# A change to a kernel

A Trainium2 kernel in raw Bass. Each change is traced through the code before it is run; then its result is given, and at the end why.

## The inputs

From the reference program:

~~~python
D_MODEL = 1024
BATCH = 1
SEQ = 256
DEPTH = 2
DN_HEADS = 8
DN_DK = 128
DN_DV = 128
DN_CONV = 4
DN_CHUNK = 64
SB_HEADS = 8
SB_DH = 64
SB_BLOCK = 128
D_FF = 3584
N_EXPERTS = 8
TOP_K = 2
MOE_BLOCK = 128
EPS = 1e-6
N_DENSE = (DEPTH + 1) // 2
N_MOE = DEPTH // 2
N_BRANCH = 2
DN_QK = DN_HEADS * DN_DK
DN_V = DN_HEADS * DN_DV
SB_W = SB_HEADS * SB_DH
_WIDTHS = (2 * DN_QK + DN_V, DN_V, DN_HEADS, DN_HEADS, SB_W, SB_W, SB_W, N_BRANCH * D_MODEL)
IN_COLS = sum(_WIDTHS)
SPLIT_AT = tuple(int(s) for s in np.cumsum(_WIDTHS)[:-1])
DEPTH_2 = 1
N_MEM = 256
SSD_D_INNER = D_MODEL
SSD_HEAD_DIM = 64
SSD_HEADS = SSD_D_INNER // SSD_HEAD_DIM
SSD_GROUPS = 4
SSD_HEADS_PER_GROUP = SSD_HEADS // SSD_GROUPS
SSD_STATE = 128
SSD_CONV = 4
SSD_CHUNK = 128
SSD_CONV_DIM = SSD_D_INNER + 2 * SSD_GROUPS * SSD_STATE
DIL_PAIRS = ((128, 1), (512, 4), (2048, 16))
DIL_HEADS_PER_GROUP = 4
DIL_HEAD_DIM = 64
DIL_HEADS = len(DIL_PAIRS) * DIL_HEADS_PER_GROUP
MEM_HEADS = 4
OFF_Z = 0
def setup_inputs(seed=0):
    out = dict(first_inputs(seed))
    for name, value in second_inputs(seed + 1).items():
        if name != "x":
            out[name + "_2"] = value
    return out
def setup_inputs(seed=0):
    import zlib
    import numpy as np
    out = dict(_drawn_inputs(seed))
    spreads = {}
    factors = {'dn_out_norm': 2.702,
     'router_b': 3.534,
     'dil_q_norm_w_2': 5.625,
     'dil_k_norm_w_2': 4.982,
     'mem_norm_w_2': 5.187,
     'mem_q_norm_w_2': 7.384,
     'mem_k_norm_w_2': 6.007,
     'ssd_conv_b_2': 8.0,
     'ssd_d_2': 8.0,
     'ssd_norm_w_2': 5.355,
     'norm_ffn_w_2': 3.814}
    for name, (base, spread) in spreads.items():
        noise = np.random.default_rng([zlib.crc32(name.encode()), seed]).standard_normal(out[name].shape)
        drawn = base * np.exp(spread * noise) if base else spread * noise
        out[name] = __import__('jax').numpy.asarray(drawn.astype(out[name].dtype))
    for name, factor in factors.items():
        out[name] = (out[name] * factor).astype(out[name].dtype)
    return out
~~~

## The kernel

This version passes the check below. Parts that the changes do not touch are left out, as marked.

~~~python
from contextlib import ExitStack
import numpy as np
import concourse.bass as bass
from concourse import mybir
F32 = mybir.dt.float32
U32 = mybir.dt.uint32
I32 = mybir.dt.int32
ALU = mybir.AluOpType
ACT = mybir.ActivationFunctionType
AX = mybir.AxisListType
P = 128
T = 256
TT = T // P
D = 1024
KC = D // P
EPS = 1e-6
NEG = -1.0e30
R = 3
SLOT = 4096
NSIG = 24
L = 2
# ... lines 22 to 43 left out
NK = 128
TOPK = 16
def constants():
# ... lines 47 to 49 left out
    cols = {
# ... lines 51 to 75 left out
    for n, v in cols.items():
# ... lines 77 to 104 left out
class Kern:
    def __init__(self, nc, ctx, a):
        self.nc, self.ctx, self.a = nc, ctx, a
        self.banks = [[ctx.enter_context(nc.semaphore(f"stage{p}_signal{i}")) for i in range(NSIG)] for p in range(2)]
        self.stage_no = 0
        self.loaded = [ctx.enter_context(nc.semaphore(f"weights_loaded{s}")) for s in range(R)]
        self.used = ctx.enter_context(nc.semaphore("weights_used"))
# ... lines 112 to 114 left out
        self.ps = ctx.enter_context(nc.psum_tensor("psum_all", [P, 8, 512], F32))
        self.issued = 0
    def sb(self, name, shape, dt=F32, ctx=None):
        return (ctx or self.ctx).enter_context(self.nc.sbuf_tensor(name, shape, dt))
    def add_group(self, name, n, loads, each=1):
        g0 = len(self.value)
        self.start[name] = g0
        self.groups.append((name, g0, n, loads, each))
        for g in range(g0, g0 + n):
            self.slot_count[g % R] += 16 * each
            self.value.append(self.slot_count[g % R])
    def load_value(self, g, it=0, each=1):
        return self.value[g] + it * (16 * each)
    def issue(self, sp, upto):
        upto = min(upto, len(self.value))
        for name, g0, n, loads, each in self.groups:
            lo, hi = max(self.issued, g0), min(upto, g0 + n)
            if lo >= hi:
                continue
            def one(q, it, g0=g0, loads=loads):
                g = g0 + q
                wait = it * R + (g - R + 1)
                if not isinstance(wait, int) or wait > 0:
                    sp.wait_ge(self.used, wait)
                for dst, src in loads(q, it, self.ring[:, g % R]):
                    sp.dma_start(dst, src).then_inc(self.loaded[g % R], 16)
            i = lo - g0
            end = hi - g0
# ... lines 143 to 155 left out
    def stage(self, name):
        return Stage(self, name)
class Stage:
    def __init__(self, k, name):
        self.k, self.name = k, name
    def __enter__(self):
        k = self.k
        self.ctx = ExitStack()
        self.sems = iter(k.banks[k.stage_no % 2])
        self.block = self.ctx.enter_context(k.nc.Block())
# ... lines 166 to 169 left out
    def signals(self, n):
        return [next(self.sems) for _ in range(n)]
    def clear_last(self, pool):
        for s in self.cleared:
            pool.sem_clear(s)
    def __exit__(self, *e):
        return self.ctx.__exit__(*e)
def over_rounds(eng, n, body):
# ... lines 178 to 183 left out
        for it in range(full):
# ... lines 185 to 190 left out
def linear(k, group, n, h, dest, blk0, each=1, ahead=R):
    g0 = k.start[group]
    with k.stage(group) as st:
        block = st.block
        psum_free, copied = st.signals(2)
        @block.gpsimd
        def _(pool):
            st.clear_last(pool)
        @block.sync
        def _(sp):
            k.issue(sp, g0 + n + ahead)
        @block.tensor
        def _(pe):
            def panel(q, it):
                s = (g0 + q) % R
                pe.wait_ge(k.loaded[s], k.load_value(g0 + q, it, each))
                pe.wait_ge(psum_free, it * R + (q + 1))
                w = k.ring[:, s].rearrange("p (c n) -> p c n", c=KC)
# ... lines 209 to 212 left out
                mm.then_inc(k.used, 1)
            over_rounds(pe, n, panel)
        @block.scalar
        def _(act):
            act.sem_inc(psum_free, R)
            def panel(q, it):
                s = (g0 + q) % R
                act.wait_ge(k.used, it * R + (g0 + q + 1))
                src = k.ps[:, 2 * s:2 * s + 2, :].rearrange("p b (j t) -> p (b j) t", j=2)
                act.activation(dest[:, bass.ds(it * (4 * R) + (blk0 + 4 * q), 4)], src, ACT.Copy).then_inc(psum_free, 1)
            over_rounds(act, n, panel)
# ... lines 224 to 227 left out
def place_rows(ps, rows, p0=0):
    return ps[p0:p0 + rows, :, :].rearrange("p b (j t) -> p (b j) t", j=2)
PARAMS = [
    (0, 0, 48, "ada_b0", "ada_b", 0), (0, 48, 8, "norm_mix0", "norm_mix", 0), (0, 56, 8, "norm_ffn0", "norm_ffn", 0),
    (0, 64, 1, "out_norm0", "dn_out_norm", 0), (0, 65, 8, "c", "c", 0), (0, 73, 8, "final_norm", "final_norm", None),
    (1, 0, 48, "ada_b1", "ada_b", 1), (1, 48, 8, "norm_mix1", "norm_mix", 1), (1, 56, 8, "norm_ffn1", "norm_ffn", 1),
# ... lines 234 to 240 left out
def prologue(k):
    a = k.a
    with ExitStack() as ctx:
# ... lines 244 to 246 left out
        with k.stage("prologue") as st:
            block = st.block
            in_tables, in_rows, in_x, rows_zero, turned, moved, exp_a = st.signals(7)
            n_rows = [0]
            @block.gpsimd
            def _(pool):
                pool.memset(rows[:], 0.0).then_inc(rows_zero, 1)
            @block.sync
            def _(sp):
                sp.dma_start(k.tables[:], a["table_main"]).then_inc(in_tables, 16)
                sp.dma_start(xrow[:], a["x"][0].rearrange("(i p) d -> p i d", p=P)).then_inc(in_x, 16)
                k.issue(sp, R)
# ... lines 259 to 262 left out
                for tile, r0, n, name, src, layer in PARAMS:
                    v = a[src] if layer is None else a[src][layer]
                    v = v.rearrange("j (b p) -> (j b) p", p=P) if len(v.shape) == 2 else v.rearrange("(b p) -> b p", p=P)
                    load(rows[r0:r0 + n, tile, :], v)
                    k.col_at[name] = (tile, r0)
# ... lines 268 to 270 left out
                for r, src in ((82, "mem_q_norm_w_2"), (85, "mem_k_norm_w_2")):
                    for i, (c0, w0, n) in enumerate(((0, 0, 128), (0, 128, 64), (64, 0, 64), (0, 64, 128))):
                        row = r + (0, 1, 1, 2)[i]
                        load(rows[row:row + 1, 4, c0:c0 + n], a[src][:, w0:w0 + n])
                load(skip[:], a["ssd_d_2"].to_broadcast([P, SSH]))
                k.col_at.update(dil_q=(4, 80), dil_k=(4, 81), mem_q=(4, 82), mem_k=(4, 85), ssd_d=(4, 88))
                for l in range(L):
# ... lines 278 to 285 left out
                sp.wait_ge(in_rows, n_rows[0])
            @block.tensor
            def _(pe):
                pe.wait_ge(in_tables, 16)
                pe.wait_ge(in_x, 16)
                for c in range(KC):
                    for i in range(TT):
                        mm = pe.transpose(half(k.ps, c)[:, i * P:(i + 1) * P], xrow[:, i, c * P:(c + 1) * P], k.ident)
                mm.then_inc(turned, 1)
                pe.wait_ge(in_rows, n_rows[0])
                for i in range(NPT):
                    mm = pe.transpose(k.ps[:, 4 + i // 4, (i % 4) * P:(i % 4 + 1) * P], rows[:, i, :], k.ident)
                mm.then_inc(turned, 1)
            @block.scalar
            def _(act):
                act.wait_ge(turned, 1)
                act.activation(k.xT[:], place_rows(k.ps, P)[:, 0:KC], ACT.Copy).then_inc(moved, 1)
                act.wait_ge(turned, 2)
                act.activation(k.cols[:, 0:4], k.ps[:, 4, :].rearrange("p (i r) -> p i r", i=4), ACT.Copy).then_inc(moved, 1)
                act.activation(k.cols[:, 4:5], k.ps[:, 5:6, 0:P], ACT.Copy).then_inc(moved, 1)
                act.wait_ge(moved, 3)
                act.activation(k.c_act[:], k.col("c", 0, 8), ACT.Silu).then_inc(moved, 1)
                act.wait_ge(in_rows, n_rows[0])
                for e in range(2):
                    act.activation(k.cols[64 * e:64 * e + 64, 4, 88:96],
                                   skip[64 * e:64 * e + 64].rearrange("p (b e) -> p e b", e=2)[:, e], ACT.Copy).then_inc(moved, 1)
                for n, i in ((DNH, 0), (DNH, 2), (SSH, 4)):
                    act.activation(k.nega[0:n, i:i + 1], k.hp[0:n, i:i + 1], ACT.Exp).then_inc(exp_a, 1)
            @block.vector
            def _(dve):
                dve.wait_ge(exp_a, 3)
                for n, i in ((DNH, 0), (DNH, 2), (SSH, 4)):
                    ins = dve.tensor_scalar(k.nega[0:n, i:i + 1], k.nega[0:n, i:i + 1], -1.0, None, ALU.mult)
                ins.then_inc(moved, 1)
# ... lines 320 to 363 stand in the diff
        rs = k.sb(f"rs_{name}", [P, T], ctx=ctx)
        with k.stage(name) as st:
            block = st.block
            squared, summed, mean, root, chain, done = st.signals(6)
            @block.gpsimd
            def _(pool):
                st.clear_last(pool)
            @block.scalar
            def _(act):
                for c in range(0, KC, 2):
                    act.activation(sq[:, c:c + 2], src[:, c:c + 2], ACT.Square).then_inc(squared, 1)
                act.wait_ge(mean, 1)
                act.activation(rs[:], rs[:], ACT.Sqrt).then_inc(root, 1)
            @block.tensor
            def _(pe):
                for c in range(KC):
                    pe.wait_ge(squared, c // 2 + 1)
                    mm = pe.matmul(half(k.ps, 0), k.ones, sq[:, c], start=(c == 0), stop=(c == KC - 1))
                mm.then_inc(summed, 1)
            @block.vector
            def _(dve):
                link = Chain(dve, chain)
                dve.wait_ge(summed, 1)
                dve.tensor_scalar(rs[:], half(k.ps, 0), 1.0 / D, EPS, ALU.mult, ALU.add).then_inc(mean, 1)
                dve.wait_ge(root, 1)
                link(dve.reciprocal(rs[:], rs[:]))
                link(dve.tensor_tensor(out[:], src[:], row_bc(rs[:], KC), ALU.mult))
                for c in range(KC):
                    if shift is None:
                        dve.tensor_scalar(out[:, c], out[:, c], scale[:, c:c + 1], None, ALU.mult).then_inc(done, 1)
                    else:
                        dve.tensor_scalar(out[:, c], out[:, c], scale[:, c:c + 1], shift[:, c:c + 1],
                                          ALU.mult, ALU.add).then_inc(done, 1)
def head_gates(k, name, w, n, ia, cols_g, rows_g, cols_b=None, rows_b=None, whole=False, out_b=None, keep=None):
    with ExitStack() as ctx:
# ... lines 399 to 403 left out
        with k.stage(name) as st:
            block = st.block
            projected, biased, act_chain, logged, dve_chain, sums, turned, turned_out, spread, moved, has_beta = st.signals(11)
# ... lines 407 to 411 left out
            def _(pool):
                st.clear_last(pool)
# ... lines 414 to 438 left out
            def _(dve):
# ... lines 440 to 442 left out
                dve.tensor_scalar(z[0:n], half(k.ps, 0)[0:n], k.hp[0:n, ia + 1:ia + 2], None, ALU.add).then_inc(biased, 1)
                dve.wait_ge(logged, 1)
                link(dve.scalar_tensor_tensor(sp_[0:n], z[0:n], 0.0, sp_[0:n], ALU.max, ALU.add))
                link(dve.tensor_scalar(z[0:n], sp_[0:n], k.nega[0:n, ia:ia + 1], None, ALU.mult))
                if whole:
                    dve.tensor_tensor_scan(g[0:n], one[0:n], z[0:n], 0.0, ALU.mult, ALU.add).then_inc(sums, 1)
                else:
                    for i in range(TT):
                        ts = slice(i * P, (i + 1) * P)
                        ins = dve.tensor_tensor_scan(g[0:n, ts], one[0:n, ts], z[0:n, ts], 0.0, ALU.mult, ALU.add)
                    ins.then_inc(sums, 1)
                dve.wait_ge(turned, 1)
                for m, (_, cols, _) in enumerate(made):
                    dve.tensor_copy(cols[:], k.ps[:, 2, 2 * m * n:(2 * m + 2) * n].rearrange("p (i h) -> p i h", i=TT)).then_inc(turned_out, 1)
            @block.scalar
            def _(act):
# ... lines 459 to 467 left out
                for m, (_, rows) in enumerate(rowed):
                    for hh in range(0, n, 4):
                        act.wait_ge(spread, done + 1)
                        act.activation(rows[:, hh:hh + 4], place_rows(k.ps, P)[:, 8 + 4 * (done % 2):12 + 4 * (done % 2)], ACT.Copy).then_inc(moved, 1)
                        done += 1
def conv_silu(k, name, blk0, n, conv, bias=None):
    with ExitStack() as ctx:
        tmp = k.sb(f"tmp_{name}", [P, 2, T], ctx=ctx)
        with k.stage(name) as st:
            block = st.block
            tmp_free, step, tmp_ready = st.signals(3)
            tile, r0 = k.col_at[conv]
            @block.gpsimd
            def _(pool):
                st.clear_last(pool)
            @block.vector
            def _(dve):
                with dve.Fori(0, n // 2) as it:
                    for q in range(2):
                        x = k.proj[:, bass.ds(it * 2 + (blk0 + q), 1)]
                        y = tmp[:, q:q + 1]
                        def tap(j, q=q, it=it):
                            return k.cols[:, tile, bass.ds(it * 2 + (r0 + j * n + q), 1)]
                        dve.wait_ge(tmp_free, it * 2 + (q + 1))
                        dve.tensor_scalar(y, x, tap(3), None, ALU.mult).then_inc(step, 1)
                        for s in range(1, 4):
                            dve.wait_ge(step, it * 6 + (3 * q + s))
                            dve.scalar_tensor_tensor(y[:, :, s:T], x[:, :, 0:T - s], tap(3 - s), y[:, :, s:T],
                                                     ALU.mult, ALU.add).then_inc(step if s < 3 else tmp_ready, 1)
            @block.scalar
            def _(act):
                act.sem_inc(tmp_free, 2)
                with act.Fori(0, n // 2) as it:
                    for q in range(2):
                        act.wait_ge(tmp_ready, it * 2 + (q + 1))
                        b = 0.0 if bias is None else k.cols[:, k.col_at[bias][0], bass.ds(it * 2 + (k.col_at[bias][1] + q), 1)]
                        act.activation(k.proj[:, bass.ds(it * 2 + (blk0 + q), 1)], tmp[:, q:q + 1], ACT.Silu, bias=b).then_inc(tmp_free, 1)
def unit_rows(k, name, specs, ones):
    with ExitStack() as ctx:
        sq = k.sb(f"sq_{name}", [P, 8, T], ctx=ctx)
        with k.stage(name) as st:
            block = st.block
            squared, summed, mean, root, chain, done = st.signals(6)
            @block.gpsimd
            def _(pool):
                st.clear_last(pool)
            @block.scalar
            def _(act):
                for i, (b0, n, factor, eps, w) in enumerate(specs):
                    if i:
                        act.wait_ge(done, i)
                    act.activation(sq[:, 0:n], k.proj[:, b0:b0 + n], ACT.Square).then_inc(squared, 1)
                    act.wait_ge(mean, i + 1)
                    act.activation(sq[:, 0:n], sq[:, 0:n], ACT.Sqrt).then_inc(root, 1)
            @block.tensor
            def _(pe):
                for i, (b0, n, factor, eps, w) in enumerate(specs):
                    pe.wait_ge(squared, i + 1)
                    for c in range(0, n, 2):
                        mm = pe.matmul(k.ps[:, c // 2, :], ones, sq[:, c:c + 2], start=True, stop=True)
                    mm.then_inc(summed, 1)
            @block.vector
            def _(dve):
                link = Chain(dve, chain)
                for i, (b0, n, factor, eps, w) in enumerate(specs):
                    dve.wait_ge(summed, i + 1)
                    dve.tensor_scalar(sq[:, 0:n], place_rows(k.ps, P)[:, 0:n], factor, eps, ALU.mult, ALU.add).then_inc(mean, 1)
# ... lines 535 to 541 left out
def delta_rule(k, l):
    H = DNH
    SYS = [(c, hh) for c in range(TT) for hh in (0, 4)]
    with ExitStack() as ctx:
# ... lines 546 to 551 left out
        unit_rows(k, f"delta_unit{l}", [(Q0, 8, float(P), EPS * P, None), (K0, 8, 1.0, EPS, None)], k.ones)
# ... lines 553 to 561 left out
        with k.stage(f"delta_products{l}") as st:
            block = st.block
            turned, taken, multiplied, spread, decayed, chain, facs, facs_e, in_level, ends = st.signals(10)
            @block.gpsimd
            def _(pool):
                st.clear_last(pool)
            @block.sync
            def _(sp):
                sp.dma_start(level[:], k.a["table_level"].rearrange("p (n t) -> p n t", n=7)).then_inc(in_level, 16)
                sp.wait_ge(in_level, 16)
# ... lines 572 to 587 left out
            def _(dve):
# ... lines 589 to 592 left out
                for g, (c, hh) in enumerate(SYS):
                    for e in range(4):
                        dve.scalar_tensor_tensor(decay[:, g, e], grow[:, hh + e, c * P:(c + 1) * P], gcol[:, c, hh + e:hh + e + 1],
                                                 k.neg_le, ALU.subtract, ALU.add).then_inc(spread, 1)
# ... lines 597 to 615 left out
            def _(act):
                act.wait_ge(facs, 1)
                for c in range(2):
                    act.activation(fac[:, c], fac[:, c], ACT.Exp).then_inc(facs_e, 1)
                for g in range(4):
                    act.wait_ge(spread, 4 * g + 4)
                    act.activation(decay[:, g], decay[:, g], ACT.Exp).then_inc(decayed, 1)
                act.activation(grow[:, :, P:T], grow[:, :, P:T], ACT.Exp).then_inc(ends, 1)
        mt = k.proj[:, V0:V0 + 8].rearrange("p b (j t) -> p (b j) t", j=2).rearrange("p (g e) t -> p g e t", g=4)
        px = k.proj[:, K0:K0 + 8].rearrange("p b (j t) -> p (b j) t", j=2).rearrange("p (g e) t -> p g e t", g=4)
        with k.stage(f"delta_inverse{l}") as st:
# ... lines 627 to 631 left out
            def _(pool):
                st.clear_last(pool)
# ... lines 634 to 685 left out
            def _(act):
                for n in range(28):
                    act.wait_ge(right, n + 1)
                    if n >= 4:
                        act.wait_ge(both, n - 4 + 1)
                    act.activation(px[:, n % 4], bank(n % 2), ACT.Copy).then_inc(copied, 1)
# ... lines 692 to 694 left out
        with k.stage(f"delta_outputs{l}") as st:
# ... lines 696 to 700 left out
            def _(pool):
                st.clear_last(pool)
# ... lines 703 to 725 left out
            def _(act):
                act.wait_ge(first, 1)
                act.activation(v0[:, 0], banks(0), ACT.Copy).then_inc(first_out, 1)
                act.wait_ge(first, 2)
                act.activation(nw, banks(2), ACT.Copy, scale=-1.0).then_inc(first_out, 1)
                act.wait_ge(second, 1)
                act.activation(s1, banks(4), ACT.Copy).then_inc(second_out, 1)
                act.wait_ge(third, 1)
                act.activation(v0[:, 1], banks(0), ACT.Copy).then_inc(third_out, 1)
                act.wait_ge(second, 2)
                act.activation(o4[:, :, :, 0:P], banks(6), ACT.Copy).then_inc(second_out, 1)
                act.wait_ge(fourth, 1)
                act.activation(o4[:, :, :, P:T], banks(2), ACT.Copy).then_inc(third_out, 1)
    with ExitStack() as ctx:
        sq = k.sb(f"sq_out{l}", [P, 8, T], ctx=ctx)
        with k.stage(f"delta_norm{l}") as st:
# ... lines 742 to 745 left out
            def _(pool):
                st.clear_last(pool)
            @block.scalar
            def _(act):
                act.activation(sq[:], k.o[:, 0:8], ACT.Square).then_inc(squared, 1)
                act.activation(z, z, ACT.Silu).then_inc(squared, 1)
                act.wait_ge(mean, 1)
                act.activation(sq[:], sq[:], ACT.Sqrt).then_inc(root, 1)
            @block.tensor
            def _(pe):
                pe.wait_ge(squared, 1)
                for c in range(4):
                    mm = pe.matmul(k.ps[:, c, :], k.ones, sq[:, 2 * c:2 * c + 2], start=True, stop=True)
                mm.then_inc(summed, 1)
            @block.vector
            def _(dve):
                link = Chain(dve, chain)
                dve.wait_ge(summed, 1)
                dve.tensor_scalar(sq[:], place_rows(k.ps, P)[:, 0:8], 1.0 / P, EPS, ALU.mult, ALU.add).then_inc(mean, 1)
# ... lines 765 to 770 left out
def to_tokens(k, name, blk0, n, out):
    with k.stage(name) as st:
        turned, moved = st.signals(2)
        block = st.block
        @block.gpsimd
        def _(pool):
            st.clear_last(pool)
        @block.tensor
        def _(pe):
            for b in range(n):
                for i in range(TT):
                    mm = pe.transpose(place_rows(k.ps, P)[:, b, i * P:(i + 1) * P], k.proj[:, blk0 + b, i * P:(i + 1) * P], k.ident)
                mm.then_inc(turned, 1)
        @block.scalar
        def _(act):
            act.wait_ge(turned, n)
            for i in range(TT):
                act.activation(out[:, i].rearrange("p (b d) -> p b d", b=n), place_rows(k.ps, P)[:, 0:n, i * P:(i + 1) * P], ACT.Copy).then_inc(moved, 1)
def stick_breaking(k, l):
    W = T + P
    with ExitStack() as ctx:
# ... lines 792 to 796 left out
        with k.stage(f"sb_heads{l}") as st:
            block = st.block
            scored, z_ready, act_chain, logged, dve_chain, summed_in, summed, shifted, attn, out_ready, out_taken = st.signals(11)
            H = SBH
# ... lines 801 to 803 left out
            def _(pool):
                st.clear_last(pool)
            @block.tensor
            def _(pe):
# ... lines 808 to 822 left out
                def mix(h):
# ... lines 824 to 826 left out
                    r0 = 64 * (h % 2)
# ... lines 828 to 838 left out
            def _(dve):
# ... lines 840 to 848 left out
                def third(h):
# ... lines 850 to 852 left out
                    dve.tensor_tensor(diag(zz), diag(zz), row_bc(k.neg_lt, 2), ALU.add).then_inc(shifted, 1)
# ... lines 854 to 861 left out
            def _(act):
# ... lines 863 to 876 left out
                def take(b):
                    act.wait_ge(out_ready, 2 * b + 2)
                    act.activation(k.o[:, 8 + b], k.ps[:, 4 + b % 2, 0:T], ACT.Copy).then_inc(out_taken, 1)
# ... lines 880 to 886 left out
def branches(k, name, parts, gates, wout, gate):
    n_all = sum(len(p) for p, _ in parts) + 2
    first = parts[0][0][0][0]
    with ExitStack() as ctx:
        merged = k.sb(f"merged_{name}", [P, KC, T], ctx=ctx)
        tmp = k.sb(f"tmp_{name}", [P, KC, T], ctx=ctx)
        with k.stage(name) as st:
# ... lines 894 to 896 left out
            def _(pool):
                st.clear_last(pool)
            @block.sync
            def _(sp):
                k.issue(sp, first + n_all + R)
# ... lines 902 to 904 left out
            def _(act):
                for i in range(len(parts)):
                    act.activation(gate_of(i), gate_of(i), ACT.Sigmoid).then_inc(opened, 1)
# ... lines 908 to 910 left out
            def _(pe):
                for i, (panels, src0) in enumerate(parts):
# ... lines 913 to 915 left out
                    if wide:
                        total = sum(p[1] for p in panels)
                        if total > 4 or len(panels) > 1:
                            for g, kb in panels:
                                pe.wait_ge(k.loaded[g % R], k.value[g])
                        else:
                            pe.wait_ge(k.loaded[panels[0][0] % R], k.value[panels[0][0]])
# ... lines 923 to 930 left out
                        mm.then_inc(k.used, len(panels))
                    else:
                        for m, (g, _) in enumerate(panels):
                            pe.wait_ge(k.loaded[g % R], k.value[g])
# ... lines 935 to 939 left out
                            mm.then_inc(k.used, 1)
                pe.wait_ge(taken, len(parts))
                for m in range(2):
                    g = wout + m
                    pe.wait_ge(k.loaded[g % R], k.value[g])
# ... lines 945 to 949 left out
                    mm.then_inc(k.used, 1)
            @block.vector
            def _(dve):
                link = Chain(dve, chain)
                n_used = first
                for i, (panels, _) in enumerate(parts):
                    n_used += len(panels)
                    dve.wait_ge(k.used, n_used)
# ... lines 958 to 961 left out
                    else:
                        dve.wait_ge(taken, i)
                        link(dve.tensor_tensor(tmp[:], ps, gate_of(i), ALU.mult))
                        dve.tensor_tensor(merged[:], merged[:], tmp[:], ALU.add).then_inc(taken, 1)
                for j in range(KC):
                    dve.wait_ge(k.used, n_used + 1 + j // 4)
# ... lines 968 to 972 left out
def swiglu(k, group, experts, gate, weight=None):
    g0 = k.start[group]
    F = FF // 512
    with ExitStack() as ctx:
# ... lines 977 to 979 left out
        with k.stage(group) as st:
# ... lines 981 to 984 left out
            def _(pool):
                st.clear_last(pool)
                pool.memset(zero[:], 0.0).then_inc(zeroed, 1)
# ... lines 988 to 996 left out
            def _(sp):
# ... lines 998 to 1003 left out
                def rnd(e, f):
                    for q in range(R):
                        slot = k.ring[:, (g0 + q) % R]
                        sp.wait_ge(k.used, (e * F + f) * R + (g0 + q - R + 1))
# ... lines 1008 to 1013 left out
                        sp.dma_start(dst, src).then_inc(k.loaded[(g0 + q) % R], 16)
# ... lines 1015 to 1022 left out
            def _(pe):
# ... lines 1024 to 1026 left out
                def rnd(e, f):
                    it = e * F + f
                    for q in range(2):
                        pe.wait_ge(k.loaded[(g0 + q) % R], k.load_value(g0 + q, it))
# ... lines 1031 to 1037 left out
                    pe.wait_ge(k.loaded[(g0 + 2) % R], k.load_value(g0 + 2, it))
                    w2 = k.ring[:, (g0 + 2) % R].rearrange("p (b n) -> p b n", b=4)
                    for j in range(4):
# ... lines 1041 to 1044 left out
                        if j == 0:
                            mm.then_inc(k.used, 2)
                        if j == 3:
                            mm.then_inc(k.used, 1)
# ... lines 1049 to 1062 left out
            def _(dve):
                def rnd(e, f):
                    it = e * F + f
                    for j in range(4):
                        dve.wait_ge(silued, it * 4 + (j + 1))
                        dve.wait_ge(k.used, it * R + g0)
                        if weight is None:
                            dve.tensor_tensor(act_t[:, j:j + 1], s[:, j:j + 1], half(k.ps, 2 * j + 1).unsqueeze(1), ALU.mult).then_inc(hidden, 1)
                        else:
                            dve.tensor_tensor(s[:, j:j + 1], s[:, j:j + 1], half(k.ps, 2 * j + 1).unsqueeze(1), ALU.mult).then_inc(weighed, 1)
                            dve.wait_ge(weighed, it * 4 + (j + 1))
                            dve.tensor_tensor(act_t[:, j:j + 1], s[:, j:j + 1], weight[:, bass.ds(e, 1)], ALU.mult).then_inc(hidden, 1)
                over(dve, rnd)
                dve.wait_ge(out_done, 1)
                for j in range(KC):
                    dve.scalar_tensor_tensor(k.xT[:, j], acc[j], gate[:, j:j + 1], k.xT[:, j], ALU.mult, ALU.add).then_inc(chain, 1)
def router(k, weight):
    with ExitStack() as ctx:
# ... lines 1081 to 1088 left out
        with k.stage("router") as st:
# ... lines 1090 to 1092 left out
            def _(pool):
                st.clear_last(pool)
# ... lines 1095 to 1111 left out
            def _(dve):
# ... lines 1113 to 1127 left out
                dve.tensor_tensor(wt[:], wt[:], w2[:], ALU.add).then_inc(weighed, 1)
            @block.scalar
            def _(act):
                act.wait_ge(apart, 1)
                act.activation(pr[:, :, 1], pr[:, :, 1], ACT.Exp).then_inc(exped, 1)
                act.wait_ge(turned, 1)
                act.activation(wr[:], k.ps[0:NE, 2, 0:T], ACT.Copy).then_inc(turned_out, 1)
                act.wait_ge(spread, 1)
                act.activation(weight[:], place_rows(k.ps, P)[:, 8:16], ACT.Copy).then_inc(moved, 1)
def memory_keys(k, mk, mv):
    with ExitStack() as ctx:
        mt = k.sb("memT", [P, KC, T], ctx=ctx)
        with ExitStack() as c2:
            rows = k.sb("mem_rows", [P, TT, D], ctx=c2)
            with k.stage("memory_load") as st:
# ... lines 1143 to 1145 left out
                def _(pool):
                    st.clear_last(pool)
                @block.sync
                def _(sp):
                    sp.dma_start(rows[:], k.a["mem_2"][0].rearrange("(i p) d -> p i d", p=P)).then_inc(in_mem, 16)
                @block.tensor
                def _(pe):
                    pe.wait_ge(in_mem, 16)
                    for c in range(KC):
                        for i in range(TT):
                            mm = pe.transpose(half(k.ps, c)[:, i * P:(i + 1) * P], rows[:, i, c * P:(c + 1) * P], k.ident)
                    mm.then_inc(turned, 1)
                @block.scalar
                def _(act):
                    act.wait_ge(turned, 1)
                    act.activation(mt[:], place_rows(k.ps, P)[:, 0:KC], ACT.Copy).then_inc(moved, 1)
# ... lines 1162 to 1167 left out
        with k.stage("memory_k_move") as st:
            moved, = st.signals(1)
            @st.block.gpsimd
            def _(pool):
                st.clear_last(pool)
            @st.block.scalar
            def _(act):
                act.activation(mk[:], k.proj[:, 0:6], ACT.Copy).then_inc(moved, 1)
# ... lines 1176 to 1180 left out
        def _(pool):
            st.clear_last(pool)
        @st.block.sync
        def _(sp):
            sp.dma_start(dst, k.a[name]).then_inc(in_table, 16)
            sp.wait_ge(in_table, 16)
def memory_unit(k, name, b0, w, masks):
    with ExitStack() as ctx:
        sq = k.sb(f"sq_{name}", [P, 6, T], ctx=ctx)
        with k.stage(name) as st:
# ... lines 1191 to 1193 left out
            def _(pool):
                st.clear_last(pool)
            @block.scalar
            def _(act):
                act.activation(sq[:], k.proj[:, b0:b0 + 6], ACT.Square).then_inc(squared, 1)
                act.wait_ge(mean, 1)
                act.activation(sq[:], sq[:], ACT.Sqrt).then_inc(root, 1)
# ... lines 1201 to 1210 left out
            def _(dve):
                link = Chain(dve, chain)
                dve.wait_ge(summed, 1)
                dve.tensor_scalar(sq[:], place_rows(k.ps, P)[:, 0:6], 1.0 / MD, EPS, ALU.mult, ALU.add).then_inc(mean, 1)
# ... lines 1215 to 1219 left out
def ssd(k):
    W = T + P
    with ExitStack() as ctx:
# ... lines 1223 to 1229 left out
        with k.stage("ssd_products") as st:
# ... lines 1231 to 1233 left out
            def _(pool):
                st.clear_last(pool)
# ... lines 1236 to 1246 left out
            def _(dve):
                dve.wait_ge(turned, 1)
                for i in range(TT):
                    src = place_rows(k.ps, P)[:, 0:8, i * P:(i + 1) * P].rearrange("p b (h e) -> p b h e", h=2)
                    dt = dtcol[:, i].rearrange("p (b h) -> p b h", b=8).unsqueeze(3).to_broadcast([P, 8, 2, 64])
                    dve.tensor_tensor(xdt[:, i].rearrange("p (b h e) -> p b h e", b=8, h=2), src, dt, ALU.mult).then_inc(moved, 1)
            @block.scalar
            def _(act):
                act.wait_ge(multiplied, 1)
                act.activation(cb[:], k.ps[:, 4:8, 0:W], ACT.Copy).then_inc(moved, 1)
        dec = k.sb("ssd_decay", [P, 4, W], ctx=ctx)
        with k.stage("ssd_heads") as st:
            block = st.block
            spread, placed, exped, chain, weights, out_ready, out_taken = st.signals(7)
            H = SSH
            @block.gpsimd
            def _(pool):
                st.clear_last(pool)
            @block.tensor
            def _(pe):
                def row(h):
# ... lines 1268 to 1270 left out
                def mix(h):
# ... lines 1272 to 1274 left out
                    r0 = 64 * (h % 2)
# ... lines 1276 to 1284 left out
            def _(dve):
                def place(h):
# ... lines 1287 to 1291 left out
                    dve.scalar_tensor_tensor(d[:, 0:P], r[:, 0:P], a0, k.neg_le, ALU.subtract, ALU.add).then_inc(placed, 1)
                    dve.tensor_scalar(d[:, P:T], r[:, P:T], a0, None, ALU.subtract).then_inc(placed, 1)
                    dve.scalar_tensor_tensor(d[:, T:W], r[:, P:T], a1, k.neg_le, ALU.subtract, ALU.add).then_inc(placed, 1)
# ... lines 1295 to 1297 left out
                def take(b):
                    dve.wait_ge(out_ready, 2 * b + 2)
                    dve.scalar_tensor_tensor(k.o[:, b], k.proj[:, XS0 + b], k.col("ssd_d", b, 1), k.ps[:, 4 + b % 2, 0:T],
                                             ALU.mult, ALU.add).then_inc(out_taken, 1)
# ... lines 1302 to 1309 left out
            def _(act):
                for h in range(H):
                    act.wait_ge(placed, 3 * h + 3)
                    act.activation(dec[:, h % 4], dec[:, h % 4], ACT.Exp).then_inc(exped, 1)
    with ExitStack() as ctx:
        sq = k.sb("ssd_sq", [P, 8, T], ctx=ctx)
        rs = k.sb("ssd_rs", [P, 4, T], ctx=ctx)
        with k.stage("ssd_norm") as st:
# ... lines 1318 to 1321 left out
            def _(pool):
                st.clear_last(pool)
            @block.scalar
            def _(act):
                act.activation(z, z, ACT.Silu).then_inc(squared, 1)
                act.wait_ge(gated, 1)
                act.activation(sq[:], k.o[:, 0:8], ACT.Square).then_inc(squared, 1)
                act.wait_ge(mean, 1)
                act.activation(rs[:], rs[:], ACT.Sqrt).then_inc(root, 1)
            @block.tensor
            def _(pe):
                pe.wait_ge(squared, 2)
                for q in range(SSG):
                    for e in range(2):
                        mm = pe.matmul(half(k.ps, q), k.ones, sq[:, 2 * q + e], start=(e == 0), stop=(e == 1))
                mm.then_inc(summed, 1)
            @block.vector
            def _(dve):
# ... lines 1340 to 1344 left out
                dve.tensor_scalar(rs[:], place_rows(k.ps, P)[:, 0:4], 1.0 / (2 * P), EPS, ALU.mult, ALU.add).then_inc(mean, 1)
# ... lines 1346 to 1356 left out
def rope(k):
    with ExitStack() as ctx:
# ... lines 1359 to 1365 left out
        with k.stage("rope") as st:
# ... lines 1367 to 1369 left out
            def _(pool):
                st.clear_last(pool)
            @block.sync
            def _(sp):
                sp.dma_start(posi[:], k.a["positions_2"]).then_inc(in_pos, 16)
            @block.tensor
            def _(pe):
                for c in range(6):
                    pe.matmul(k.ps[:, c, :], k.perm, k.proj[:, DQ0 + 2 * c:DQ0 + 2 * c + 2], start=True, stop=True).then_inc(rotated, 1)
                pe.wait_ge(pos_f, 1)
                pe.matmul(k.ps[:, 7, 0:T], k.ones[0:1, :], posf[:], start=True, stop=True).then_inc(spread, 1)
# ... lines 1381 to 1405 left out
            def _(act):
                act.wait_ge(angled, 1)
                act.activation(sn[:], sn[:], ACT.Sin).then_inc(sined, 1)
                act.activation(cs[:], cs[:], ACT.Sin).then_inc(sined, 1)
def softmax_heads(k, name, n_items, width, score, scale, mask, mix, n_out, dst0):
    WM = max(width(n) for n in range(n_items))
    with ExitStack() as ctx:
        sc = k.sb(f"scores_{name}", [P, 2, WM], ctx=ctx)
        pt = k.sb(f"probs_{name}", [P, WM], ctx=ctx)
        st_ = k.sb(f"stats_{name}", [P, 4, 2], ctx=ctx)
        with k.stage(name) as st:
# ... lines 1417 to 1421 left out
            def _(pool):
                st.clear_last(pool)
# ... lines 1424 to 1472 left out
            def _(act):
# ... lines 1474 to 1477 left out
                def move(n):
# ... lines 1479 to 1481 left out
                    act.activation(pt[:, 0:width(n)], flat(4)[:, 0:width(n)], ACT.Copy).then_inc(moved, 1)
# ... lines 1483 to 1490 left out
def dilated(k):
# ... lines 1492 to 1494 left out
    with ExitStack() as ctx:
# ... lines 1496 to 1510 left out
        def mix(pe, n, pt):
            j, i = n // 2, n % 2
            r0 = 64 * (j % 2)
# ... lines 1514 to 1548 left out
def peer_choice(k, i1t, i2t, gt):
    H = PH
    with ExitStack() as ctx:
        qt = k.sb("peer_q", [P, 2 * H, T], ctx=ctx)
        linear(k, "peer_query", 4, k.h, qt, 0, ahead=2)
        sc = k.sb("peer_scores", [P, TT, 2 * H, NK], ctx=ctx)
# ... lines 1555 to 1561 left out
                def _(pool):
                    st.clear_last(pool)
                @block.sync
                def _(sp):
                    sp.dma_start(kn[:], k.a["peer_sub_keys_2"][0].rearrange("h c k d -> k (h c) d")).then_inc(in_keys, 16)
# ... lines 1567 to 1580 left out
                def _(act):
                    act.wait_ge(turned, 1)
                    act.activation(kt[:], four(0), ACT.Copy).then_inc(moved, 1)
                    for i in range(TT):
                        act.wait_ge(scored, i + 1)
                        act.activation(sc[:, i], four(4 * (1 - i)), ACT.Copy).then_inc(scores_out, 1)
# ... lines 1587 to 1601 left out
            def _(pool):
                st.clear_last(pool)
# ... lines 1604 to 1641 left out
            def _(act):
                act.wait_ge(apart, 1)
                act.activation(top[:], top[:], ACT.Exp).then_inc(exped, 1)
                act.wait_ge(turned, 1)
                for n, out in enumerate((i1t, i2t, gt)):
                    act.activation(out[:], half(k.ps, n), ACT.Copy).then_inc(moved, 1)
            @block.tensor
            def _(pe):
                pe.wait_ge(chosen, 4)
                for n, src in enumerate((key[:, 0], key[:, 1], top[:])):
                    for i in range(TT):
                        mm = pe.transpose(half(k.ps, n)[:, i * P:(i + 1) * P], src[:, i].rearrange("p h r -> p (h r)"), k.ident)
                mm.then_inc(turned, 1)
# ... lines 1655 to 1663 left out
            def _(pool):
                st.clear_last(pool)
# ... lines 1666 to 1686 left out
            def _(act):
                act.sem_inc(moved, 2)
                with act.Fori(0, T // Q) as it:
                    for b in range(2):
                        act.wait_ge(multiplied, it * 2 + b + 3)
                        act.activation(grid[:, :, bass.ds(it * Q + 4 * b, 4)], k.ps[:, b, :].rearrange("p (q j) -> p j q", q=4), ACT.Copy).then_inc(moved, 1)
def peer_experts(k, grid, dt):
    g0 = k.start["peer"]
# ... lines 1695 to 1704 left out
            def _(pool):
                st.clear_last(pool)
                pool.memset(zrow[:], 0.0).then_inc(zeroed, 1)
                pool.memset(zero, 0.0).then_inc(zeroed, 1)
            @block.sync
            def _(sp):
                k.issue(sp, g0 + NP + R)
# ... lines 1712 to 1805 left out
            def _(pool):
                st.clear_last(pool)
            @block.tensor
            def _(pe):
                for i in range(TT):
                    for c in range(KC):
                        mm = pe.transpose(k.ps[:, 2 * i + c // 4, (c % 4) * P:(c % 4 + 1) * P], k.xT[:, c, i * P:(i + 1) * P], k.ident)
                    mm.then_inc(turned, 1)
            @block.scalar
            def _(act):
                for i in range(TT):
                    act.wait_ge(turned, i + 1)
                    act.activation(rows[:, i].rearrange("p (b n) -> p b n", b=2), k.ps[:, 2 * i:2 * i + 2, :], ACT.Copy).then_inc(moved, 1)
            @block.sync
            def _(sp):
                for i in range(TT):
                    sp.wait_ge(moved, i + 1)
                    sp.dma_start(out[0, i * P:(i + 1) * P, :], rows[:, i, :]).then_inc(stored, 16)
                sp.wait_ge(stored, 16 * TT)
def setup(k):
    a = k.a
    k.ring = k.sb("weight_ring", [P, R, SLOT])
    k.xT = k.sb("residual", [P, KC, T])[:]
    k.h = k.sb("hidden_in", [P, KC, T])[:]
    k.cols = k.sb("param_cols", [P, NPT, P])
    k.col_at = {}
    k.mod = k.sb("mod", [P, L, 48])
    k.c_act = k.sb("c_act", [P, KC])
# ... lines 1834 to 1844 left out
    k.ident, k.ones, k.tri_ge, k.ones64 = table("ident"), table("ones"), table("tri_ge"), table("ones64")
    k.neg_le, k.msk_lt, k.neg_lt = table("neg_le"), table("msk_lt"), table("neg_lt")
    k.iota, k.perm, k.inv = table("iota"), table("perm"), table("inv")
    def col(name, i, n):
        tile, r0 = k.col_at[name]
        return k.cols[:, tile, r0 + i:r0 + i + n]
    k.col = col
# ... lines 1852 to 1946 left out
        turned = k.sb("down_turned", [P, KC, P], ctx=ctx)
# ... lines 1948 to 1962 left out
    main, _, level, memh, dil = constants()
    given = {n: np.ascontiguousarray(inputs[n]) for n in _INS}
    given.update(table_main=main, table_level=level, table_memh=memh, table_dil=dil)
# ... lines 1966 to 1973 left out
~~~

## The check

Each version is built for the chip and then run in the instruction-level simulator with its race detector on. The run must end, and the outputs must be finite and agree with the reference within bounds. A version can fail by a data race, a semaphore race, a deadlock, NaN or inf, wrong values, a read of memory that it has not written, or a refusal by the build. The simulator fills memory that was never written with NaN and refuses most reads of bytes that still belong to an earlier tile.

## Change 1, to the kernel above

~~~diff
--- before.py
+++ after.py
@@ -320,44 +320,57 @@
 def modulation(k):
     g0 = k.start["ada0"]
     n = 12
-    with k.stage("modulation") as st:
-        block = st.block
-        psum_free, added, scaled = st.signals(3)
-        @block.gpsimd
-        def _(pool):
-            st.clear_last(pool)
-        @block.sync
-        def _(sp):
-            k.issue(sp, g0 + 2 * n + R)
-        @block.tensor
-        def _(pe):
-            for l in range(L):
-                def panel(q, it, g=g0 + l * n, l=l):
-                    s = (g + q) % R
-                    pe.wait_ge(k.loaded[s], k.load_value(g + q, it))
-                    pe.wait_ge(psum_free, it * R + (l * n + q + 1))
-                    w = k.ring[:, s].rearrange("p (c n) -> p c n", c=KC)
-                    for j in range(4):
+    with ExitStack() as ctx:
+        row = k.sb("mod_row", [1, R, 512], ctx=ctx)
+        with k.stage("modulation") as st:
+            block = st.block
+            row_moved, turned, added, scaled = st.signals(4)
+            @block.gpsimd
+            def _(pool):
+                st.clear_last(pool)
+            @block.sync
+            def _(sp):
+                k.issue(sp, g0 + 2 * n + R)
+            @block.tensor
+            def _(pe):
+                for l in range(L):
+                    def panel(q, it, g=g0 + l * n, l=l):
+                        s = (g + q) % R
+                        pe.wait_ge(k.loaded[s], k.load_value(g + q, it))
+                        pe.wait_ge(row_moved, it * R + (l * n + q + 1))
+                        w = k.ring[:, s].rearrange("p (c n) -> p c n", c=KC)
                         for c in range(KC):
-                            mm = pe.matmul(k.ps[:, s, j:j + 1], w[:, c, j * P:(j + 1) * P], k.c_act[:, c:c + 1],
-                                           start=(c == 0), stop=(c == KC - 1))
-                    mm.then_inc(k.used, 1)
-                over_rounds(pe, n, panel)
-        @block.vector
-        def _(dve):
-            dve.sem_inc(psum_free, R)
-            for l in range(L):
-                def panel(q, it, g=g0 + l * n, l=l):
-                    dve.wait_ge(k.used, it * R + (g + q + 1))
-                    tile, r0 = k.col_at[f"ada_b{l}"]
-                    dve.tensor_tensor(k.mod[:, l, bass.ds(it * (4 * R) + 4 * q, 4)], k.ps[:, (g + q) % R, 0:4],
-                                      k.cols[:, tile, bass.ds(it * (4 * R) + (r0 + 4 * q), 4)], ALU.add).then_inc(psum_free, 1)
-                over_rounds(dve, n, panel)
-            dve.wait_ge(psum_free, 2 * n + R)
-            for l in range(L):
-                for j, w in ((1, "norm_mix"), (4, "norm_ffn")):
-                    sc = k.mod[:, l, 8 * j:8 * j + 8]
-                    dve.scalar_tensor_tensor(sc, sc, 1.0, k.col(f"{w}{l}", 0, 8), ALU.add, ALU.mult).then_inc(scaled, 1)
+                            mm = pe.matmul(k.ps[0:1, s, :], k.c_act[:, c:c + 1], w[:, c], start=(c == 0), stop=(c == KC - 1))
+                        mm.then_inc(k.used, 1)
+                        pe.wait_ge(row_moved, it * R + (l * n + q + 4))
+                        for j in range(4):
+                            mm = pe.matmul(k.ps[:, 3 + s, j:j + 1], row[0:1, s, j * P:(j + 1) * P], k.ones[0:1, 0:1],
+                                           start=True, stop=True)
+                        mm.then_inc(turned, 1)
+                    over_rounds(pe, n, panel)
+            @block.scalar
+            def _(act):
+                act.sem_inc(row_moved, R)
+                for l in range(L):
+                    def panel(q, it, g=g0 + l * n, l=l):
+                        s = (g + q) % R
+                        act.wait_ge(k.used, it * R + (g + q + 1))
+                        act.activation(row[0:1, s, :], k.ps[0:1, s, :], ACT.Copy).then_inc(row_moved, 1)
+                    over_rounds(act, n, panel)
+            @block.vector
+            def _(dve):
+                for l in range(L):
+                    def panel(q, it, g=g0 + l * n, l=l):
+                        dve.wait_ge(turned, it * R + (l * n + q + 1))
+                        tile, r0 = k.col_at[f"ada_b{l}"]
+                        dve.tensor_tensor(k.mod[:, l, bass.ds(it * (4 * R) + 4 * q, 4)], k.ps[:, 3 + (g + q) % R, 0:4],
+                                          k.cols[:, tile, bass.ds(it * (4 * R) + (r0 + 4 * q), 4)], ALU.add).then_inc(added, 1)
+                    over_rounds(dve, n, panel)
+                dve.wait_ge(added, 2 * n)
+                for l in range(L):
+                    for j, w in ((1, "norm_mix"), (4, "norm_ffn")):
+                        sc = k.mod[:, l, 8 * j:8 * j + 8]
+                        dve.scalar_tensor_tensor(sc, sc, 1.0, k.col(f"{w}{l}", 0, 8), ALU.add, ALU.mult).then_inc(scaled, 1)
 def rms(k, name, src, out, scale, shift=None, upto=0):
     with ExitStack() as ctx:
         sq = k.sb(f"sq_{name}", [P, KC, T], ctx=ctx)
~~~

### Trace

1. The diff has one hunk, in `modulation`.
   - An `ExitStack` and `row = k.sb("mod_row", [1, R, 512])` are added: fp32, 3·512·4 = 6144 bytes per partition.
   - Signals go from `psum_free, added, scaled` to `row_moved, turned, added, scaled`.
   - The tensor queue now makes one row `k.ps[0:1, s, :]` per panel (banks 0 to 2). It then turns that row into four columns at `k.ps[:, 3 + s, j:j + 1]` (banks 3 to 5).
   - A scalar block is new. It copies PSUM row to `row[0:1, s, :]`, with `row_moved` preloaded by R.
   - The vector block reads bank `3 + (g + q) % R` after `turned` and increments `added`. Its `psum_free` increments and preload are gone, and its final wait becomes `added >= 2 * n`.

2. Shapes of the first product. `w` views the 4096-element slot as 8 × 512, so `w[:, c]` is [128, 512] and the stationary `k.c_act[:, c:c + 1]` is [128, 1]. The output is [1, 512] fp32, 2048 bytes, exactly one bank. `start` holds at c = 0 only and nothing else opens a group in bank s meanwhile, so eight terms accumulate. `c_act` was written in the prologue by the Silu activation. This operand set closes.

3. Shapes of the turn. `row[0:1, s, j*P:(j+1)*P]` is [1, 128] stationary and `k.ones[0:1, 0:1]` is [1, 1] moving, giving [128, 1]. Column j receives row element j·128 + p times 1, provided the table holds ones, which `rms` relies on when it multiplies its sum by 1/D. Does `start=True` at j = 1 spoil column 0? The Trainium skill's PSUM page says `first_mm` clears bits and not data, so the four columns remain. The result matches the old layout: partition p, block 4q + j.

4. Semaphore numbers for `row_moved`. It starts at 0 and `act.sem_inc(row_moved, R)` makes it 3. For panel 0 the tensor queue waits for 1, satisfied by the preload. It then multiplies, increments `used`, and waits for 4, met only after the scalar copy of panel 0. Panel 1 waits for 2, then 5; panel 13 (l = 1, q = 1) waits for 14, then 17; panel 23 waits for 24, then 27 = 3 + 24. Only the scalar queue raises it, one at a time, so each value names one copy.

5. Can the handshake lock? The scalar queue waits `k.used >= it * R + (g + q + 1)`, raised by the first eight matmuls before the second tensor wait. The scalar copy does not depend on the turn or on the vector queue. The loads issued by `sp` depend on `used`. The vector queue depends on `turned`. No cycle is formed. The rounds work out as 12 / 3 = 4 per layer, and l·n = 12 keeps slot order because 12 is a multiple of 3.

6. Reuse of `row`. Panel 3 writes `row[0:1, 0]` again. Its copy waits for `used` of panel 3, incremented by a matmul issued after panel 0's turn matmuls on the tensor queue. The Trainium skill's TensorE page says matmuls start and complete in program order, so the turn of panel 0 has read its row. Reuse of PSUM bank s by panel 3 follows the scalar copy of panel 0, because the second wait in panel 0 (`>= 4`) sat earlier in the same queue. Both close.

7. Ring reuse. `mm.then_inc(k.used, 1)` hangs on the c = 7 matmul, the last that reads the ring slot; the turn reads only `row` and `ones`. The number of `used` increments is unchanged at 24. This closes.

8. Reuse of banks 3 to 5. The vector read of panel 0 is `k.ps[:, 3 + (g + q) % R, 0:4]`, released by `turned >= 1`. Panel 3 has the same s, so its turn writes the same four columns of the same bank. Which wait keeps the panel 3 turn behind the panel 0 vector read? In the old code the vector instruction raised `psum_free` and the tensor queue waited on it. In the new code the tensor queue waits on `k.loaded`, `row_moved` and `row_moved` again.

9. Each of those is followed back. `row_moved >= 7` for panel 3 comes from the scalar copy of panel 3, which waited only on `k.used`. `k.used` is raised by the tensor queue itself. `k.loaded` comes from DMAs that `issue` gates on `k.used`. The vector queue's increments go to `added` and `scaled`; `added` is waited on solely by `dve.wait_ge(added, 2 * n)`, on the vector queue. So no path leads from a vector read back to the tensor queue within this stage.

10. The consequence with numbers: after `turned` reaches 1, the tensor queue may go through panels 1, 2 and 3 and write bank 3 + s while the vector read of panel 0 is still pending. Weight transfers of 2 MiB per panel usually give the vector queue time, so the values could come out right in a simulated run. The ordering is nevertheless absent for all 21 later panels, across the layer boundary as well (panel 9 against panel 12). The Trainium skill's PSUM page also treats two engines on one bank and quadrant at once as a collision.

11. Remaining places. The final vector wait `added >= 24` equals 2·12 increments, so `scaled` works on finished `mod` entries. Banks 4 and 5 were read by the prologue's scalar queue, in an earlier stage block. The 4 signals fit in NSIG = 24. The growth of 6 KiB is temporary; the full total cannot be formed from the printed lines.

12. Weighing: arithmetic, shapes and the `row` handshake hold. The one fault is the lost release of the turned banks from the vector queue to the tensor queue. It stands on every schedule as an unordered read and write of PSUM, which a race detector can be expected to report before any value is compared. Forecast: a data race on banks 3 to 5.

Verdict before the run: it fails with a data race (chance of passing: 5 in 100).

### Result

The version failed with a data race.

~~~text
PsumBankConflict: PSUM bank conflict (core 0): PE WRITE(psum_all) and the earlier DVE READ(psum_all) both use PSUM bank 3, partitions 0-31, and nothing orders them: the earlier instruction is DVE instruction #4 and engine PE is only synchronized with DVE instructions through #3.
Prior Instruction I-467 : DVE TensorTensor out=[dt.float32@mod_set:R[DVE_tmp_474][[96, 128], [1, 4]]] in=[dt.float32@psum_all_set+1536:[[4096, 128], [1, 4]], dt.float32@param_cols_set:R[DVE_tmp_472][[640, 128], [1, 4]]] op=AluOpType.add  update:S[stage1_signal2]++1
Current Instruction I-296 :  PE Matmult wait:S[stage1_signal0]>=R[PE_tmp_293] out=[dt.float32@psum_all_set+1536:[[4096, 128], [1, 1]]] in=[dt.float32@tables_set+128:[[1153, 1], [1, 1]], dt.float32@mod_row_set:[[1536, 1], [1, 128]]] start_tensor_calc=True stop_tensor_calc=True tile_size=(32, 128) tile_position=(0, 0) 
~~~

## Trying a fix

Steps 8 to 10 found it. `psum_all` offset 1536 is bank 3, slot 0. The PE turn waits only on `stage1_signal0`, `row_moved`; DVE instruction #4 raises `stage1_signal2`, `added`, which PE never awaits, so PE stays synchronized through #3.

~~~diff
--- before.py
+++ after.py
@@ -344,4 +344,5 @@
                         mm.then_inc(k.used, 1)
                         pe.wait_ge(row_moved, it * R + (l * n + q + 4))
+                        pe.wait_ge(added, it * R + (l * n + q + 1))
                         for j in range(4):
                             mm = pe.matmul(k.ps[:, 3 + s, j:j + 1], row[0:1, s, j * P:(j + 1) * P], k.ones[0:1, 0:1],
@@ -360,4 +361,5 @@
             @block.vector
             def _(dve):
+                dve.sem_inc(added, R)
                 for l in range(L):
                     def panel(q, it, g=g0 + l * n, l=l):
@@ -367,5 +369,5 @@
                                           k.cols[:, tile, bass.ds(it * (4 * R) + (r0 + 4 * q), 4)], ALU.add).then_inc(added, 1)
                     over_rounds(dve, n, panel)
-                dve.wait_ge(added, 2 * n)
+                dve.wait_ge(added, 2 * n + R)
                 for l in range(L):
                     for j, w in ((1, "norm_mix"), (4, "norm_ffn")):
~~~

With `added` preloaded by 3, panel 0 waits for 1 and panel 3 for 4, which the vector add of panel 0 supplies; panel 23 needs 24. The last vector wait becomes 27 = 24 + 3. No cycle arises, since each add depends only on turns up to its own panel. No signal or memory is added. The remaining risk is a second fault in the `row` handshake or in a later stage, which the early stop would have hidden. Chance of passing: 91 in 100.

The patched version passed the check.

The run confirms that the handed-in patch closes the reported conflict and that no second fault lay behind it in this check; it was not run on a chip. It cures the fault and keeps the row product, the scalar copy and the turn. It gives up only a tensor queue running more than three panels ahead of the vector adds, a limit that the original `psum_free` also set. The three edits were tested together, not singly.

## Why change 1 failed

The rule is that, within one stage block, a write to a PSUM bank and quadrant that another engine has read there needs a wait that leads back to the last reader; the Trainium skill's PSUM page asks for semaphores that guard each bank and quadrant. Before the change, the `psum_free` increment on the vector add itself protected these lines.

On a chip (not run), a late vector read could get overwritten columns, or a collision error with wrong data per the PSUM page; slow weight loads may hide it.

The trace in hindsight. The forecast was right. Steps 8 and 9 decided it, and both hold. The recounts hold as well: `row_moved` reaches 3 + 24 = 27, 24 panels leave 21 later reuses, and panel 12 reuses panel 9's bank. Step 5's round count rests on `over_rounds`, whose body is partly left out. Step 10's doubt, that the values may still be right when the loads are slow, is not settled: the checker stopped first. The failing run confirms the missing order for bank 3 alone; banks 4 and 5 follow from the same code. The patched version passed with all three banks guarded.

To carry over. When a change adds or moves a reused PSUM bank, or changes which engine reads it, trace for each bank the wait that keeps the next write behind its actual last reader.
